# A change to a kernel

A Trainium2 kernel in raw Bass. Each change is traced through the code before it is run; then its result is given, and at the end why.

## The inputs

From the reference program:

~~~python
D_MODEL = 1024
BATCH = 1
SEQ = 1024
DEPTH = 1
DEC_BATCH = 8
DEC_SEQ = 4
PAST_LEN = 4096
PAGE_SIZE = 128
POOL_WINDOWS = (2, 4, 8, 16)
N_POOL_GROUPS = len(POOL_WINDOWS)
POOL_WIDTH = D_MODEL // 2
POOL_GROUP = POOL_WIDTH // N_POOL_GROUPS
POOL_HIST = max(POOL_WINDOWS) - 1
ATTN_GROUPS = ((128, 1), (512, 4), (2048, 16))
N_ATTN_GROUPS = len(ATTN_GROUPS)
HEAD_DIM = 64
HEADS_PER_GROUP = D_MODEL // 256
GROUP_WIDTH = HEADS_PER_GROUP * HEAD_DIM
ROPE_THETA = 10000.0
QB = 128
D_FF = 11 * D_MODEL // 4
CONV_W = 3
RMS_EPS = 1e-6
GATE_OFF = POOL_WIDTH + 3 * N_ATTN_GROUPS * GROUP_WIDTH
IN_WIDTH = GATE_OFF + 2 * D_MODEL
kernel_name = 'hybrid_pool_dilated_attn_convffn_step'
_drawn_inputs = setup_inputs
def setup_inputs(seed: int = 0) -> dict:
    key = jax.random.key(seed)
    ks = iter(jax.random.split(key, 32))
    def nrm(shape, scale):
        return scale * jax.random.normal(next(ks), shape, jnp.float32)
    wb = [min(w, PAST_LEN) for w, _ in ATTN_GROUPS]
    kvs = (DEPTH, DEC_BATCH)
    hd = (HEADS_PER_GROUP, HEAD_DIM)
    return {
        'x_prompt': nrm((BATCH, SEQ, D_MODEL), 1.0),
        'x_sample': nrm((DEC_BATCH, DEC_SEQ, D_MODEL), 1.0),
        'state_pool': nrm((DEPTH, DEC_BATCH, POOL_HIST, POOL_WIDTH), 1.0),
        'cache_k_w128': nrm(kvs + (wb[0],) + hd, 1.0),
        'cache_v_w128': nrm(kvs + (wb[0],) + hd, 1.0),
        'cache_k_w512': nrm(kvs + (wb[1],) + hd, 1.0),
        'cache_v_w512': nrm(kvs + (wb[1],) + hd, 1.0),
        'cache_k_w2048': nrm(kvs + (wb[2],) + hd, 1.0),
        'cache_v_w2048': nrm(kvs + (wb[2],) + hd, 1.0),
        'state_ffn_conv': nrm((DEPTH, DEC_BATCH, CONV_W - 1, 2 * D_FF), 1.0),
        'norm_mix_pre': 1.0 + nrm((DEPTH, D_MODEL), 0.05),
        'norm_mix_post': 1.0 + nrm((DEPTH, D_MODEL), 0.05),
        'norm_ffn_pre': 1.0 + nrm((DEPTH, D_MODEL), 0.05),
        'norm_ffn_post': 1.0 + nrm((DEPTH, D_MODEL), 0.05),
        'w_in': nrm((DEPTH, D_MODEL, IN_WIDTH), D_MODEL ** -0.5),
        'b_gate': nrm((DEPTH, 2 * D_MODEL), 0.1),
        'pool_w': nrm((DEPTH, N_POOL_GROUPS, POOL_GROUP, POOL_GROUP), POOL_GROUP ** -0.5),
        'pool_scale': 1.0 + nrm((DEPTH, POOL_WIDTH), 0.1),
        'w_branch_pool': nrm((DEPTH, POOL_WIDTH, D_MODEL), POOL_WIDTH ** -0.5),
        'w_branch_attn': nrm((DEPTH, GROUP_WIDTH, D_MODEL), GROUP_WIDTH ** -0.5),
        'w_out': nrm((DEPTH, D_MODEL, D_MODEL), D_MODEL ** -0.5),
        'ffn_w_up': nrm((DEPTH, D_MODEL, 2 * D_FF), D_MODEL ** -0.5),
        'ffn_conv_w': nrm((DEPTH, CONV_W, 2 * D_FF), CONV_W ** -0.5),
        'ffn_conv_b': nrm((DEPTH, 2 * D_FF), 0.02),
        'ffn_w_down': nrm((DEPTH, D_FF, D_MODEL), D_FF ** -0.5),
    }
def setup_inputs(seed=0):
    import zlib
    import numpy as np
    out = dict(_drawn_inputs(seed))
    spreads = {}
    factors = {'ffn_conv_b': 3.542}
    for name, (base, spread) in spreads.items():
        noise = np.random.default_rng([zlib.crc32(name.encode()), seed]).standard_normal(out[name].shape)
        drawn = base * np.exp(spread * noise) if base else spread * noise
        out[name] = __import__('jax').numpy.asarray(drawn.astype(out[name].dtype))
    for name, factor in factors.items():
        out[name] = (out[name] * factor).astype(out[name].dtype)
    return out
~~~

## The kernel

This version passes the check below. Parts that the changes do not touch are left out, as marked.

~~~python
from contextlib import ExitStack
import numpy as np
import concourse.bass as bass
from concourse import mybir
F32 = mybir.dt.float32
F32R = mybir.dt.float32r
ALU = mybir.AluOpType
ACT = mybir.ActivationFunctionType
AX_X = mybir.AxisListType.X
P = 128
D = 1024
KC = D // P
TP = 1024
NB, NT = 8, 4
TS = NB * NT
T = TP + TS
PAST = 4096
NH, DH = 4, 64
GW = NH * DH
# ... lines 20 to 26 left out
F = 2816
FC = F // P
SCALE = DH ** -0.5
EPS = 1e-6
NTILE = 9
LAST = T - P
OWN = P - TS
# ... lines 34 to 37 left out
NPAR_A, NPAR_B = 20 + 4 * FC, 4 * FC
# ... lines 39 to 49 left out
    both = np.concatenate([cos, -sin, sin], axis=1)
    rows = np.stack([first_token(g, u) + STRIDE[g] * np.arange(P) for g in range(NG) for u in range(NU)]
                    + [np.arange(LAST, T)])
# ... lines 53 to 66 left out
def build(nc, io):
    ctx = ExitStack()
    with ctx:
        def sem(name):
            return ctx.enter_context(nc.semaphore(name))
# ... lines 72 to 87 left out
        bgate, pscale, cb = cols[:, 0:16], cols[:, 16:20], cols[:, 20:20 + 2 * FC]
        taps = [cols[:, c:c + 2 * FC] for c in (NPAR_A, NPAR_A + 2 * FC, 20 + 2 * FC)]
# ... lines 90 to 94 left out
        prstd = sb("prstd", [P, 2, NTILE])
        PNAT = sb.end()
        pnat = sb("pnat", [HIST + TS, PW])
        sat = sb("sat", [TS, GW])
# ... lines 99 to 105 left out
        assert sb.end() == PNAT + 4 * D
# ... lines 107 to 120 left out
        xnat = sb("xnat", [P, NTILE, D])
# ... lines 122 to 138 left out
        xr = [sb(f"xr{s}", [P, D]) for s in range(4)]
        hn = [sb(f"hn{s}", [P, D]) for s in range(2)]
# ... lines 141 to 143 left out
        Y = X_END
# ... lines 145 to 171 left out
        gb = sb("gb", [P, D])
        junk = sb("junk", [P, D])
# ... lines 174 to 180 left out
        ba_stage = sb("ba_stage", [P, 2, D])
        ba_hi = sb("ba_hi", [P, 2, D], F32R)
        ba_lo = sb("ba_lo", [P, 2, D], F32R)
# ... lines 184 to 196 left out
        ptail = sb("ptail", [P, 4, HIST + TS])
# ... lines 198 to 211 left out
        attnT_hi = sb("attnT_hi", [P, 2, T], F32R)
        attnT_lo = sb("attnT_lo", [P, 2, T], F32R)
        wo_stage = [sb(f"wo_stage{k}", [P, D]) for k in range(4)]
        assert sb.end() <= Y
        sb = at(HT)
        wo_hi = sb("wo_hi", [P, KC, D], F32R)
        wo_lo = sb("wo_lo", [P, KC, D], F32R)
        assert sb.end() <= V
        mg_hi = [at(TW + 4 * KC * P * (3 + 2 * s))(f"mg_hi{s}", [P, KC, P], F32R) for s in range(2)]
        mg_lo = at(Z)("mg_lo", [P, KC, T], F32R)
        row = at(PNAT)("row", [P, D])
        sb = at(Z + 4 * KC * T)
        gpost = sb("gpost", [P, D])
        gb2 = sb("gb2", [P, D])
        h2_hi = at(Z)("h2_hi", [P, KC, T], F32R)
        h2_lo = at(Y)("h2_lo", [P, KC, T], F32R)
        CW_ = 2 + TP + NB * 6
        sb = at(HT)
        cext = [sb(f"cext{s}", [P, CW_]) for s in range(2)]
        cacc = [sb(f"cacc{s}", [P, T]) for s in range(2)]
        cgel = sb("cgel", [P, T])
        cact = [sb(f"cact{s}", [P, T]) for s in range(2)]
        chist = sb("chist", [P, 2, P])
        ctail = [sb(f"ctail{s}", [P, 2 + 2 * NB]) for s in range(2)]
        cnat = sb("cnat", [2 + 2 * NB, 2, P])
        sb0, sb1 = sb, at(Y)
        slots = list(enumerate((sb0, sb0, sb1, sb1)))
        wd_stage = [sb(f"wd_stage{s}", [P, D]) for s, sb in slots]
        wd_hi = [sb(f"wd_hi{s}", [P, D], F32R) for s, sb in slots]
        wd_lo = [sb(f"wd_lo{s}", [P, D], F32R) for s, sb in slots]
        as_stage = [sb(f"as_stage{s}", [P, 3 * P]) for s, sb in slots]
        as_hi = [sb(f"as_hi{s}", [P, 3 * P], F32R) for s, sb in slots]
# ... lines 244 to 250 stand in the diff
        PS = ctx.enter_context(nc.psum_tensor("PS", [P, 8, 512], F32))
        zs = nc.dram_tensor("zs", (NG, TS, QKV), F32, kind="Internal").ap()
        zv = nc.dram_tensor("zv", (NG - 1, TP, GW), F32, kind="Internal").ap()
        os_ = nc.dram_tensor("os", (NG, TP, OW), F32, kind="Internal").ap()
        ats = nc.dram_tensor("ats", (TS * NH, DH), F32, kind="Internal").ap()
        acts = nc.dram_tensor("acts", (F, T), F32, kind="Internal").ap()
        xp, xs = io["x_prompt"][0], io["x_sample"].rearrange("b t d -> (b t) d")
        w_in = io["w_in"][0].rearrange("(k p) n -> p k n", p=P)
        w_bp = io["w_branch_pool"][0].rearrange("(k p) n -> p k n", p=P)
        w_ba = io["w_branch_attn"][0].rearrange("(k p) n -> p k n", p=P)
        w_out = io["w_out"][0].rearrange("(k p) n -> p k n", p=P)
        w_up = io["ffn_w_up"][0].rearrange("(k p) n -> p k n", p=P)
        w_dn = io["ffn_w_down"][0].rearrange("(k p) n -> k p n", p=P)
        yp, ys = io["y_prompt"][0], io["y_sample"].rearrange("b t d -> (b t) d")
        caches = [(io[f"cache_k_w{w}"][0].rearrange("b w h d -> b w (h d)"),
                   io[f"cache_v_w{w}"][0].rearrange("b w h d -> b w (h d)")) for w, _ in WINDOWS]
        outs = {(n, g, s): io[f"{n}{WINDOWS[g][0]}_{s}"][0].rearrange("b w h d -> b w (h d)")
                for n in "kv" for g in range(NG) for s in "ps"}
        def rows_of(dram, g, u):
            if g == 0:
                return dram[u * P:u * P + P, :]
            if g == 1:
                return dram.rearrange("(n p r) c -> n r p c", p=P, r=4)[u % 2, u // 2]
            return dram.rearrange("(p r) c -> r p c", r=8)[u]
        def tokens(x, g, u, k):
            if u == NU:
                return x[:, k, LAST:T]
            t0, step = first_token(g, u), STRIDE[g]
            if step == 1:
                return x[:, k, t0:t0 + P]
            return x[:, k, t0:t0 + step * (P - 1) + 1:step]
        def stored(g, u):
# ... lines 283 to 296 left out
        def tile_of(n):
            return (TP, TS) if n == 8 else (n * P, P)
# ... lines 299 to 381 left out
        s_exp = sem("s_exp")
        s_pT_out = sem("s_pT_out")
        sv_in = [sem(f"sv_in{g}") for g in range(NG)]
        s_pv = sem("s_pv")
        s_oT = sem("s_oT")
        ats_out = sem("ats_out")
        wo_hi_done = sem("wo_hi_done")
        wo_lo_done = sem("wo_lo_done")
        mg_hi_done = sem("mg_hi_done")
        mg_done = sem("mg_done")
        o_mm = sem("o_mm")
        o_ss = sem("o_ss")
        o_rms = sem("o_rms")
        o_step = sem("o_step")
        o_x2 = sem("o_x2")
        chist_in = sem("chist_in")
        chist_t = sem("chist_t")
        cedge = sem("cedge")
        conv0 = [sem(f"conv0{s}") for s in range(2)]
        conv_step = sem("conv_step")
        conv_done = [sem(f"conv_done{s}") for s in range(2)]
        gelu_done = sem("gelu_done")
        act_ready = sem("act_ready")
        act_out = [sem(f"act_out{s}") for s in range(2)]
        ctail_done = sem("ctail_done")
        ctail_t = sem("ctail_t")
        cnat_done = sem("cnat_done")
        cnat_out = sem("cnat_out")
        wd_in = [sem(f"wd_in{s}") for s in range(4)]
        wd_hi_done = sem("wd_hi_done")
        wd_lo_done = sem("wd_lo_done")
        wd_used = sem("wd_used")
        f_mm = sem("f_mm")
# ... lines 415 to 421 stand in the diff
        NPAIR = PAIR_UP + FC
        N_STATE = 2 * NG + 1 + NB
        N_CACHE = 2 * NG * NB + 1
        block = ctx.enter_context(nc.Block())
        @block.sync
        def _(sp):
            def load_x(a):
                lo, hi = ((0, 2), (2, 4), (4, 8))[a]
                rows = xp[lo * P:hi * P].rearrange("(n p) d -> p n d", p=P)
                sp.dma_start(xnat[:, lo:hi, :], rows).then_inc(x_in[a], 16)
            def load_xr(n):
                if n >= 4:
                    sp.wait_ge(hn_ready[0], n - 3)
                if n < 8:
                    sp.dma_start(xr[n % 4][:, :], xp[n * P:n * P + P]).then_inc(xr_in[n % 4], 16)
                else:
                    sp.dma_start(xr[0][0:OWN, :], xp[LAST:TP]).then_inc(xr_in[0], 16)
                    sp.dma_start(xr[0][OWN:P, :], xs).then_inc(xr_in[0], 16)
            def load_qw(g, part, k):
                q, width = g * 16 + 8 * part + k, (GW, 2 * GW)[part]
                c0 = PW + g * QKV + (2 * GW, 0)[part]
                need(sp, qw_lo, q - 3)
                sp.dma_start(qw_stage[k % 4][:, 0:width], w_in[:, k, c0:c0 + width]).then_inc(qw_in[k % 4], 16)
            load_xr(0)
            load_xr(1)
            for k in range(4):
                load_qw(0, 0, k)
            load_xr(2)
            load_xr(3)
            for k in range(4, KC):
                load_qw(0, 0, k)
            load_xr(4)
            load_xr(5)
# ... lines 455 to 552 left out
            def load_ga(i):
                for a in range(2):
                    c0 = GATE + D + (2 * i + a) * P
# ... lines 556 to 577 left out
            sp.dma_start(xnat[0:TS, 8, :], xs).then_inc(x_in[2], 16)
# ... lines 579 to 582 left out
                load_tw(q + 1, 1, w_up[:, :, bass.ds(f * P + F, P)], KC)
            def load_history(f):
                sp.wait_ge(chist_t, f)
                sp.dma_start(chist[0:2 * NB, :, :], ch[:, bass.ds(f, 1)].rearrange("r o a p -> r (o a) p")).then_inc(chist_in, 16)
            load_up(0)
            sp.wait_ge(pool_set, 2)
            load_history(0)
            def shift(dst, src):
                sp.dma_start(dst, src).then_inc(cache_out, 16)
            with sp.Fori(0, NB) as b:
                for a, name in ((0, "k"), (1, "v")):
                    load_up(b * 2 + (a + 1))
                    load_history(b * 2 + (a + 1))
                    for g, (w, _) in enumerate(WINDOWS):
                        shift(outs[name, g, "s"][bass.ds(b, 1), 0:w - NT, :], caches[g][a][bass.ds(b, 1), NT:w, :])
            shift(io["pool_s"][0, :, 0:HIST - NT, :], io["state_pool"][0, :, NT:HIST, :])
            with sp.Fori(2 * NB, FC - 1) as f:
                load_up(f + 1)
                load_history(f + 1)
            def load_down(q):
                G, f = DOWN[q]
                slot, c0 = q % NWD, 3 * P * G
                wide = min(3 * P, T - c0)
                if q >= NWD:
                    sp.wait_ge(wd_lo_done, q - NWD + 1)
                if G == 0:
                    sp.wait_ge(act_out[f % 2], 16 * (f // 2 + 1))
                sp.dma_start(wd_stage[slot][:, :], w_dn[f]).then_inc(wd_in[slot], 16)
                sp.dma_start(as_stage[slot][:, 0:wide], acts[f * P:f * P + P, c0:c0 + wide]).then_inc(wd_in[slot], 16)
            load_down(0)
            load_down(1)
            for s in range(2):
                sp.wait_ge(tp_done[s], NPAIR)
# ... lines 616 to 625 stand in the diff
            for s in range(4):
                sp.wait_ge(vn_out[s], vn_stored(2, NU))
            sp.wait_ge(state_out, 16 * N_STATE)
            sp.wait_ge(cache_out, 16 * N_CACHE)
            sp.wait_ge(cnat_out, 32 * FC)
        @block.gpsimd
        def _(pool):
            pool.memset(eps[:, :], EPS).then_inc(pool_set, 1)
            def store_v(g, u):
                pool.wait_ge(v_ready, g * NTILE + u + 1)
                if u == NU:
                    pool.dma_start(zs[g, :, 2 * GW:QKV], vsm[OWN:P, :]).then_inc(zsm_out, 16)
                elif g == 0:
                    pool.dma_start(outs["v", 0, "p"][0], vr[u][:, :]).then_inc(v_out, 16)
                else:
                    pool.dma_start(zv[g - 1, u * P:u * P + P, :], vnat[u % 4][:, :]).then_inc(vn_out[u % 4], 16)
                    if g == 2 or u >= 4:
                        r0 = u * P if g == 2 else (u - 4) * P
                        pool.dma_start(outs["v", g, "p"][0, r0:r0 + P, :], vnat[u % 4][:, :]).then_inc(vn_out[u % 4], 16)
            def store_qk(g, j):
                pool.wait_ge(rope_done, g * NTILE + j + 1)
                if j == 0:
                    pool.dma_start(zs[g, :, 0:2 * GW], zr[0][OWN:P, :]).then_inc(zsm_out, 16)
                else:
                    pool.dma_start(keep_rows(outs["k", g, "p"][0], g, j - 1), zr[j % 3][:, GW:2 * GW]).then_inc(zr_out[j % 3], 16)
            def store_attn(g, u):
                n = g * NU + u
                pool.wait_ge(a_out, n + 1)
                pool.dma_start(rows_of(os_[g], g, u), ost[n % 4][:, :]).then_inc(ost_out[n % 4], 16)
            def sample_product(g, b):
                n = g * NB + b
                pool.wait_ge(sk_in[n % 2], 32 * (n // 2 + 1))
                k = kt[n % 2][:, 0:1, :].to_broadcast([P, NT, GW]) if g == 0 else kt[n % 2][:, :, :]
                pool.tensor_tensor(qb[n % 2][:, :, :], k, qb[n % 2][:, :, :], ALU.mult).then_inc(s_prod, 1)
# ... lines 660 to 666 left out
            for g in range(NG):
                for n in range(NTILE):
                    if g or n >= NU - 1:
                        store_v(g, n)
                    if g and n % 2 and n < NU:
                        beat(g - 1, 9 + n // 2)
                for j in range(NTILE):
                    beat(g, j)
            for j in range(9, 13):
                beat(NG - 1, j)
            def state(dst, src):
                pool.dma_start(dst, src).then_inc(state_out, 16)
            pool.wait_ge(zsm_out, 32 * NG)
            for g, (w, _) in enumerate(WINDOWS):
                for a, name in ((1, "k"), (2, "v")):
                    state(outs[name, g, "s"][:, w - NT:w, :],
                          zs[g, :, a * GW:(a + 1) * GW].rearrange("(b t) c -> b t c", t=NT))
            pool.wait_ge(p_nat, 1)
            state(io["pool_p"][0, 0], pnat[0:HIST, :])
            for b in range(NB):
                state(io["pool_s"][0, b, HIST - NT:HIST, :], pnat[HIST + NT * b:HIST + NT * (b + 1), :])
            pool.wait_ge(s_oT, 2)
            pool.dma_start(ats, oacc[:, :]).then_inc(ats_out, 16)
            pool.wait_ge(o_mm, 9 + 2)
            pool.memset(chist[:, :, :], 0.0).then_inc(pool_set, 1)
            with pool.Fori(0, FC // 2) as i:
                for s in range(2):
                    f = i * 2 + s
                    pool.wait_ge(act_ready, f + 1)
                    pool.dma_start(acts[bass.ds(f * P, P), :], cact[s][:, :]).then_inc(act_out[s], 16)
                    pool.wait_ge(cnat_done, f + 1)
                    cp = io["conv_p"][0, 0].rearrange("i (a f p) -> i f a p", a=2, p=P)
                    cs = io["conv_s"][0].rearrange("b i (a f p) -> (b i) f a p", a=2, p=P)
# ... lines 700 to 709 stand in the diff
                pe.nop().then_inc(s, n)
            for s in ht_turned:
                credit(s, 2)
            credit(s_pv, 3)
            credit(o_mm, 2)
            def turn_tile(u, tiles, n, s, bank):
                pe.wait_ge(hn_ready[u], n + 1)
                pe.wait_ge(ht_done[u], n + 1)
                for c in range(KC):
                    last = pe.transpose(PS[:, bank + c // 4, (c % 4) * P:(c % 4 + 1) * P],
                                        tiles[s][:, c * P:(c + 1) * P], ident[:, :])
                last.then_inc(ht_turned[u], 1)
            def v_slot(g, n):
                bank = n % 2
                if n >= 2:
                    pe.wait_ge(v_ready, g * NTILE + n - 1)
                else:
                    need(pe, rope_done, g * NTILE - 1 + n)
                if g == 0:
                    pe.wait_ge(ht_done[0], n + 1 + 2)
                for k in range(KC):
                    if n == 0:
                        pe.wait_ge(qw_lo, g * 16 + k + 1)
                    for i, (x, w) in enumerate(((hT_hi, wv_hi), (hT_hi, wv_lo), (hT_lo, wv_hi))):
                        last = pe.matmul(PS[:, bank, 0:GW], tokens(x, 0, n, k), w[:, k, :],
                                         start=(k == 0 and i == 0), stop=(k == KC - 1 and i == 2))
                last.then_inc(v_done, 1)
            def qk_slot(g, j):
                bank = (j + 1) % 2
                if j >= 2:
                    pe.wait_ge(rope_done, g * NTILE + j - 1)
                else:
                    pe.wait_ge(v_ready, g * NTILE + 8 + j)
# ... lines 743 to 761 left out
            def score_unit(g, u):
# ... lines 763 to 765 left out
                for h in range(NH):
                    c, hh = divmod(h, 2)
                    half = slice(hh * DH, hh * DH + DH)
# ... lines 769 to 828 left out
            def channels(pair, s, kc, x_hi, x_lo, free, copied, between=None, first=None):
                bank = 3 * s if first is None else first
                pe.wait_ge(tw_lo_done, pair * 2 + (s + 1 + 2))
# ... lines 832 to 879 left out
            for m in range(4):
                last = pe.transpose(PS[0:HIST + TS, 7, m * P:(m + 1) * P], ptail[:, m, :], ident[:, :])
# ... lines 882 to 915 left out
            def turn_sample():
                pe.wait_ge(s_rows_in, 16 * (NG * NH + 2 * NT * NH + 1))
                pe.wait_ge(c_lo, 4 + 1)
                for c in range(2):
                    last = pe.transpose(PS[:, 7, c * TS:(c + 1) * TS], sat[:, c * P:(c + 1) * P], ident[0:TS, 0:TS])
# ... lines 921 to 947 left out
            def out_tile(n):
                t0, rows = tile_of(n)
# ... lines 950 to 962 left out
            def turn_out(n):
                rows, bank = tile_of(n)[1], 6 if n == 8 else 4 + 2 * (n % 2)
# ... lines 965 to 992 left out
                last.then_inc(tp_done[0], 1)
            def up(f, first=False):
                if first:
                    up_first()
                pe.wait_ge(chist_in, f * 16 + 16)
                pe.wait_ge(cedge, f)
                for a in range(2):
                    last = pe.transpose(PS[:, 6, a * P:(a + 1) * P], chist[:, a, :], ident[:, :])
                last.then_inc(chist_t, 1)
                if not first:
                    channels(f + PAIR_UP, 0, KC, h2_hi, h2_lo, conv0[0], f, first=3)
                if not first:
                    turn_tails(f - 1)
                channels(f + PAIR_UP, 1, KC, h2_hi, h2_lo, conv0[1], f, first=0)
            up(0, True)
            up(1)
            with pe.Fori(2, FC) as f:
                up(f)
            turn_tails(FC - 1)
            pe.wait_ge(conv0[0], FC)
            pe.wait_ge(conv0[1], FC)
            pe.wait_ge(cnat_done, FC)
            for G in range(3):
                tiles = [(3 * G + x, (3 * G + x) % 4, x * P) for x in range(3)]
                def part(f, n, pair, t0):
                    slot, rows = (G * FC + f) % NWD, tile_of(n)[1]
                    for j, (x, w) in enumerate(((as_hi, wd_hi), (as_hi, wd_lo), (as_lo, wd_hi))):
                        for b in range(2):
                            mm = pe.matmul(PS[0:rows, 2 * pair + b, :], x[slot][:, t0:t0 + rows], w[slot][:, b * 512:(b + 1) * 512],
                                           start=(f == 0 and j == 0), stop=(f == FC - 1 and j == 2))
                    return mm
                for f in range(FC - LATE):
                    pe.wait_ge(wd_lo_done, G * FC + f + 1)
# ... lines 1026 to 1031 stand in the diff
                    for f in range(FC - LATE, FC):
                        pe.wait_ge(wd_lo_done, G * FC + f + 1)
                        mm = part(f, n, pair, t0)
                        if n % 3 == 2:
                            mm.then_inc(wd_used, 1)
                        elif f == FC - 1:
                            mm.then_inc(f_mm, 1)
        @block.scalar
        def _(act):
            def credit(s, n):
                act.nop().then_inc(s, n)
            credit(ss_done, 1)
            credit(sig_done, 1)
            def split_turned(u, n):
                t0, c0 = (TP, OWN) if n == 8 else (n * P, 0)
                bank = 2 + 2 * u + 2 * (n % 2)
                act.wait_ge(ht_turned[u], n + 1 + 2)
                act.activation(hT_hi[:, :, t0:t0 + P - c0],
                               PS[:, bank:bank + 2, :].rearrange("p b (c t) -> p (b c) t", t=P)[:, :, c0:P],
                               ACT.Copy).then_inc(ht_hi[u], 1)
            act.dma_start(ident[:, :], io["c_ident"]).then_inc(ident_in, 16)
            act.dma_start(gb[:, :], io["norm_mix_pre"][0].partition_broadcast(P)).then_inc(gain_in, 16)
            for dst, src in ((mask[:, :], io["c_mask"].rearrange("p b k -> p (b k)")), (smask[:, :], io["c_smask"]), (count[:, :, :], io["c_count"]),
                             (par_a[0:16, :], io["b_gate"][0].rearrange("(j p) -> j p", p=P)),
                             (par_a[16:20, :], io["pool_scale"][0].rearrange("(j p) -> j p", p=P)),
                             (par_a[20:20 + 2 * FC, :], io["ffn_conv_b"][0].rearrange("(j p) -> j p", p=P)),
                             (par_a[20 + 2 * FC:NPAR_A, :], io["ffn_conv_w"][0, 2].rearrange("(j p) -> j p", p=P)),
                             (par_b[:, :], io["ffn_conv_w"][0, 0:2].rearrange("a (j p) -> (a j) p", p=P))):
                act.dma_start(dst, src).then_inc(const_in, 16)
            def square(n):
                act.wait_ge(xr_in[n % 4], 16 * (n // 4 + 1 + (n == 8)))
                act.wait_ge(ss_done, n + 1)
                act.activation(junk[:, :], xr[n % 4][:, :], ACT.Square, accum_out=ss[:, 0, n:n + 1]).then_inc(ss_done, 1)
                act.wait_ge(ss_done, n + 2)
                act.activation(rms[:, 0, n:n + 1], ss[:, 0, n:n + 1], ACT.Sqrt, bias=eps[:, 0:1], scale=1.0 / D)\
                   .then_inc(rms_done[0], 1)
            def split_qw(g, part, k):
                width, dst = ((GW, wv_hi), (2 * GW, wqk_hi))[part]
                act.wait_ge(qw_in[k % 4], g * 64 + 16 * (2 * part + k // 4 + 1))
                if k == 0:
                    need(act, (v_done, qk_done)[part], g * NTILE)
                act.activation(dst[:, k, :], qw_stage[k % 4][:, 0:width], ACT.Copy).then_inc(qw_hi, 1)
# ... lines 1074 to 1132 left out
            def split_tw(pair, s, kc):
                act.wait_ge(tw_in[s], pair * 16 + 16)
                act.wait_ge(tp_done[s], pair)
                act.activation(tw_hi[s][:, 0:kc, :], tw_stage[s][:, 0:kc, :], ACT.Copy).then_inc(tw_hi_done, 1)
            def pool_ext(m):
# ... lines 1138 to 1143 left out
                act.activation(pext[:, 16 + 2 * BW:16 + TP], PS[:, 3 * s + 2, 0:BW - TS], ACT.Copy)
                act.activation(pext[:, 16 + TP:EW].rearrange("p (b t) -> p b t", t=20)[:, :, 16:20],
                               PS[:, 3 * s + 2, BW - TS:BW].rearrange("p (b t) -> p b t", t=NT), ACT.Copy)
                act.activation(pext[:, 16 + TP:EW].rearrange("p (b t) -> p b t", t=20)[:, :, 1:16],
                               PS[:, 6, m * P:m * P + NB * HIST].rearrange("p (b t) -> p b t", t=HIST), ACT.Copy)
                act.activation(ptail[:, m, :], PS[:, 3 * s + 2, BW - TS - HIST:BW], ACT.Copy).then_inc(p_ext, 1)
# ... lines 1150 to 1198 left out
            act.activation(pnat[:, :], PS[0:HIST + TS, 7, :], ACT.Copy).then_inc(p_nat, 1)
# ... lines 1200 to 1237 left out
            act.activation(attnT_hi[:, :, TP:T], PS[:, 7, 0:2 * TS].rearrange("p (c t) -> p c t", c=2), ACT.Copy).then_inc(c_hi, 1)
# ... lines 1239 to 1244 left out
            def split_merged(n):
                t0, rows = tile_of(n)
                act.wait_ge(o_mm, n + 1)
                act.activation(mg_hi[n % 2][:, :, 0:rows], merged[:, :, t0:t0 + rows], ACT.Copy).then_inc(mg_hi_done, 1)
            def post_norm(n):
                rows = tile_of(n)[1]
# ... lines 1251 to 1255 left out
                act.activation(row[0:rows, :], PS[0:rows, 2 * (n % 2):2 * (n % 2) + 2, :].rearrange("p b n -> p (b n)"), ACT.Square,
                               accum_out=pss[0:rows, 0, n:n + 1]).then_inc(o_ss, 1)
                act.wait_ge(o_ss, n + 1)
                act.activation(prms[0:rows, 0, n:n + 1], pss[0:rows, 0, n:n + 1], ACT.Sqrt, bias=eps[0:rows, 0:1],
                               scale=1.0 / D).then_inc(o_rms, 1)
            def pre_norm(n):
                rows = tile_of(n)[1]
                act.wait_ge(o_x2, n + 1 + 2)
                act.activation(row[0:rows, :], xnat[0:rows, n, :], ACT.Square, accum_out=ss[0:rows, 1, n:n + 1]).then_inc(ss_done, 1)
                act.wait_ge(ss_done, n + 1 + 10)
                act.activation(rms[0:rows, 1, n:n + 1], ss[0:rows, 1, n:n + 1], ACT.Sqrt, bias=eps[0:rows, 0:1],
                               scale=1.0 / D).then_inc(rms_done[1], 1)
            def out_turned(n):
                t0, rows = tile_of(n)
# ... lines 1270 to 1293 left out
            def split_down(q):
# ... lines 1295 to 1297 left out
                if q >= NWD:
                    act.wait_ge(wd_used, q - NWD + 1)
                act.activation(wd_hi[slot][:, :], wd_stage[slot][:, :], ACT.Copy)
                act.activation(as_hi[slot][:, 0:wide], as_stage[slot][:, 0:wide], ACT.Copy).then_inc(wd_hi_done, 1)
            def up(f, last):
                for a in range(2):
# ... lines 1304 to 1312 left out
                    act.activation(cext[a][:, 2 + 2 * BW:2 + TP], PS[:, bank + 2, 0:BW - TS], ACT.Copy)
                    act.activation(cext[a][:, 2 + TP:CW_].rearrange("p (b t) -> p b t", t=6)[:, :, 2:6],
                                   PS[:, bank + 2, BW - TS:BW].rearrange("p (b t) -> p b t", t=NT), ACT.Copy)
                    act.activation(ctail[a][:, 0:2], PS[:, bank + 2, BW - TS - 2:BW - TS], ACT.Copy)
                    act.activation(ctail[a][:, 2:2 + 2 * NB].rearrange("p (b t) -> p b t", t=2),
                                   PS[:, bank + 2, BW - TS:BW].rearrange("p (b t) -> p b t", t=NT)[:, :, 2:4], ACT.Copy)\
# ... lines 1319 to 1321 left out
                    act.activation(cacc[a][:, :], PS[:, bank:bank + 3, 0:BW], ACT.Identity,
                                   scale=taps[2][:, bass.ds(f + a * FC, 1)], bias=cb[:, bass.ds(f + a * FC, 1)])\
# ... lines 1324 to 1332 left out
            with act.Fori(1, FC - 1) as f:
                up(f, False)
            up(FC - 1, True)
            for G in range(3):
                for q in range(G * FC + 2, min((G + 1) * FC + 2, len(DOWN))):
                    split_down(q)
                for x in range(3):
                    n = 3 * G + x
                    pair = n % 4
                    if x < 2:
                        act.wait_ge(f_mm, 2 * G + x + 1)
                    else:
                        act.wait_ge(wd_used, (G + 1) * FC)
                    rows = tile_of(n)[1]
                    act.activation(fjunk[0:rows, :], PS[0:rows, 2 * pair:2 * pair + 2, :].rearrange("p b n -> p (b n)"), ACT.Square,
                                   accum_out=pss[0:rows, 1, n:n + 1]).then_inc(o_ss, 1)
                    act.wait_ge(o_ss, 9 + n + 1)
                    act.activation(prms[0:rows, 1, n:n + 1], pss[0:rows, 1, n:n + 1], ACT.Sqrt, bias=eps[0:rows, 0:1],
                                   scale=1.0 / D).then_inc(o_rms, 1)
        @block.vector
        def _(dve):
# ... lines 1354 to 1362 left out
            def reciprocals(u, part, lo, hi):
                dve.wait_ge(rms_done[u], part)
                dve.reciprocal(rstd[:, u, lo:hi], rms[:, u, lo:hi]).then_inc(rstd_done[u], 1)
                dve.wait_ge(rstd_done[u], part)
            def scale(u, n, tiles, gain):
                dve.wait_ge(ht_turned[u], n + 1)
                dve.scalar_tensor_tensor(tiles[n % 2][:, :], xr[n % 4][:, :] if u == 0 else xnat[:, n, :], rstd[:, u, n:n + 1], gain[:, :],
                                         ALU.mult, ALU.mult).then_inc(hn_ready[u], 1)
# ... lines 1371 to 1380 left out
            def low_qw(g, part, k):
                width, hi, lo = ((GW, wv_hi, wv_lo), (2 * GW, wqk_hi, wqk_lo))[part]
                dve.wait_ge(qw_hi, g * 16 + 8 * part + k + 1)
                dve.tensor_tensor(lo[:, k, :], qw_stage[k % 4][:, 0:width], hi[:, k, :].bitcast(F32),
                                  ALU.subtract).then_inc(qw_lo, 1)
            def rotate(g, j):
# ... lines 1387 to 1397 left out
                dve.tensor_tensor(rt1[:, :].rearrange("p (h c) -> p h c", c=32), z.rearrange("p (h c) -> p h c", c=32),
                                  rope[:, row:row + 1, 0:32].to_broadcast([P, 16, 32]), ALU.mult).then_inc(rope_part, 1)
                halves = z.rearrange("p (h a c) -> p h a c", a=2, c=32)
                rot = rt2[:, :].rearrange("p (h a c) -> p h a c", a=2, c=32)
                for a in range(2):
                    dve.tensor_tensor(rot[:, :, a, :], halves[:, :, 1 - a, :],
                                      rope[:, row:row + 1, 32 + 32 * a:64 + 32 * a].to_broadcast([P, 8, 32]),
                                      ALU.mult).then_inc(rope_part, 1)
                dve.wait_ge(rope_part, 3 * (slot + 1))
                dve.tensor_tensor(zr[j % 3][:, :], rt1[:, :], rt2[:, :], ALU.add).then_inc(rope_done, 1)
            def maxima(g, u):
# ... lines 1409 to 1415 left out
                add = mask[:, 2 * P:3 * P] if g == 2 else mask[:, lo:2 * P]
                for h in range(NH):
                    c, hh = divmod(h, 2)
                    last = dve.tensor_tensor_reduce(Pm[:, h, lo:2 * P], PS[:, 3 + hh, 2 * c * P + lo:2 * (c + 1) * P], add,
                                                    1.0, -3.0e38, ALU.add, ALU.max, ost[n % 4][:, GW + h:GW + h + 1])
# ... lines 1421 to 1423 left out
                dve.tensor_scalar(negm[:, :], ost[n % 4][:, GW:GW + NH], -SCALE, None, ALU.mult).then_inc(a_negm, 1)
# ... lines 1425 to 1435 left out
            def sample_scores(g, b):
                n = g * NB + b
                dve.wait_ge(s_prod, n + 1)
                dve.tensor_reduce(sct[:, g, b * (NT * NH):(b + 1) * (NT * NH)],
                                  qb[n % 2][:, :, :].rearrange("p t (h d) -> p (t h) d", d=DH), AX_X, ALU.add)\
# ... lines 1441 to 1470 left out
            def low_tw(pair, s, kc):
                dve.wait_ge(tw_hi_done, pair * 2 + (s + 1))
# ... lines 1473 to 1502 left out
            def pool_tile(m):
# ... lines 1504 to 1506 left out
                while w < POOLS[m]:
                    dst = bufs[0]
                    step(dve.tensor_tensor(dst[:, 2 * w - 1:EW], src[:, 2 * w - 1:EW], src[:, w - 1:EW - w], ALU.add))
                    src, bufs, w = dst, bufs[::-1], 2 * w
                step(dve.tensor_tensor(src[:, 16:32], src[:, 16:32], count[:, m, :], ALU.mult))
                low_tw(*((1, 0, KC), (1, 1, KC), (PAIR_GP, 0, KC), (PAIR_GP, 1, 4))[m])
                step(dve.scalar_tensor_tensor(zp[:, 0:TP], src[:, 16:16 + TP], 1.0 / w, pext[:, 16:16 + TP],
                                              ALU.mult, ALU.subtract))
                tail = [x[:, 16 + TP:EW].rearrange("p (b t) -> p b t", t=20)[:, :, 16:20] for x in (src, pext)]
                dve.scalar_tensor_tensor(zp[:, TP:T].rearrange("p (b t) -> p b t", t=NT), tail[0], 1.0 / w, tail[1],
                                         ALU.mult, ALU.subtract).then_inc(p_zp, 1)
# ... lines 1518 to 1520 left out
            def pool_scaled(m):
                bank = (3, 0, 3, 3)[m]
                dve.wait_ge(p_out_hi, m + 1)
                dve.scalar_tensor_tensor(poolT_lo[:, m, :].rearrange("p (b t) -> p b t", b=NBLK),
                                         PS[:, bank:bank + 3, 0:BW], pscale[:, m:m + 1],
                                         poolT_hi[:, m, :].rearrange("p (b t) -> p b t", b=NBLK).bitcast(F32),
                                         ALU.mult, ALU.subtract).then_inc(p_out_lo, 1)
# ... lines 1528 to 1533 left out
            sstep(dve.tensor_tensor(sq[:, 0:NT, :], snew[:, :, 0, :], srow[:, 0, 0:1, :].to_broadcast([P, NT, DH]), ALU.mult))
            sstep(dve.tensor_tensor(sq[:, NT:NT + 2, :], srow[:, 1:3, 1, :], srow[:, 1:3, 0, :], ALU.mult))
            sstep(dve.tensor_reduce(S_[:, NG * P:NK], sq[:, :, :], AX_X, ALU.add))
            sstep(dve.tensor_tensor(S_[:, NG * P:NG * P + NT], S_[:, NG * P:NG * P + NT], smask[:, P:P + NT], ALU.add))
            dve.wait_ge(s_turned, 1)
            sstep(dve.tensor_tensor(S_[:, 0:P], PS[:, 7, 0:P], smask[:, 0:P], ALU.add))
            sstep(dve.tensor_copy(S_[:, P:NG * P], PS[:, 7, P:NG * P]))
            sstep(dve.tensor_reduce(smx[:, :], S_[:, :], AX_X, ALU.max))
            dve.tensor_scalar(snm[:, :], smx[:, :], -SCALE, None, ALU.mult).then_inc(s_negm, 1)
            dve.wait_ge(s_exp, 1)
            sstep(dve.reciprocal(srd[:, :], sden[:, :]))
            sstep(dve.tensor_scalar(oacc[:, :], snew[:, 0, 1, :], P_[:, NG * P:NG * P + 1], None, ALU.mult))
            for n in range(1, NT + 2):
                v = snew[:, n, 1, :] if n < NT else srow[:, n - NT + 1, 2, :]
                sstep(dve.scalar_tensor_tensor(oacc[:, :], v, P_[:, NG * P + n:NG * P + n + 1], oacc[:, :], ALU.mult, ALU.add))
# ... lines 1549 to 1554 left out
            def gated(j, last):
# ... lines 1556 to 1560 left out
                dve.tensor_tensor(merged[:, bass.ds(j, 1), :].rearrange("p a (b t) -> p (a b) t", b=NBLK), PS[:, 3:6, 0:BW],
                                  sg[:, :].rearrange("p (b t) -> p b t", b=NBLK), ALU.mult).then_inc(merge_done, 1)
            NSTEP = 10
            def combine(n):
# ... lines 1565 to 1576 left out
                step(dve.tensor_tensor(cwt[:, :, :], ce[:, :, :], den, ALU.mult))
                step(dve.tensor_tensor(ctot[:, :], cwt[:, 0, :], cwt[:, 1, :], ALU.add))
                step(dve.tensor_tensor(ctot[:, :], ctot[:, :], cwt[:, 2, :], ALU.add))
                step(dve.reciprocal(ctot[:, :], ctot[:, :]))
                step(dve.tensor_tensor(cwt[:, :, :], ce[:, :, :], ctot[:, :].unsqueeze(1).to_broadcast([P, NG, NH]), ALU.mult))
                for g in range(NG):
                    part = dve.tensor_tensor(cnum[:, g, :].rearrange("p (h d) -> p h d", d=DH),
                                             ct[:, g, 0:GW].rearrange("p (h d) -> p h d", d=DH),
                                             cwt[:, g, :].unsqueeze(2).to_broadcast([P, NH, DH]), ALU.mult)
                step(part)
                step(dve.tensor_tensor(cnum[:, 0, :], cnum[:, 0, :], cnum[:, 1, :], ALU.add))
                step(dve.tensor_tensor(cnum[:, 0, :], cnum[:, 0, :], cnum[:, 2, :], ALU.add))
# ... lines 1589 to 1599 left out
            sstep(dve.tensor_tensor(oT[:, :], PS[0:DH, 6, P:2 * P], oT[:, :], ALU.add))
            dve.tensor_tensor(oT[:, :], PS[0:DH, 6, 2 * P:3 * P], oT[:, :], ALU.add).then_inc(s_oT, 1)
# ... lines 1602 to 1606 left out
            def gated_attn(j):
# ... lines 1608 to 1610 left out
                dve.tensor_tensor(g[:, :].rearrange("p (b t) -> p b t", b=NBLK), PS[:, bank:bank + 3, 0:BW],
                                  g[:, :].rearrange("p (b t) -> p b t", b=NBLK), ALU.mult).then_inc(ba_used, 1)
                dve.wait_ge(ba_used, j + 1)
                dve.tensor_tensor(merged[:, j, :], merged[:, j, :], g[:, :], ALU.add).then_inc(sum_done, 1)
# ... lines 1615 to 1619 left out
            sstep(dve.tensor_tensor(oacc[:, :], PS[:, 6, NG * P:NG * P + DH], oacc[:, :], ALU.add))
            dve.tensor_scalar(oacc[:, :], oacc[:, :], srd[:, 0:1], None, ALU.mult).then_inc(s_oT, 1)
# ... lines 1622 to 1629 left out
            dve.tensor_tensor(attnT_lo[:, :, TP:T], PS[:, 7, 0:2 * TS].rearrange("p (c t) -> p c t", c=2),
# ... lines 1631 to 1651 left out
            def low_merged(n):
                t0, rows = tile_of(n)
# ... lines 1654 to 1656 left out
            def residual(n):
                rows = tile_of(n)[1]
                dve.wait_ge(o_rms, n + 1)
                dve.reciprocal(prstd[0:rows, 0, n:n + 1], prms[0:rows, 0, n:n + 1]).then_inc(o_step, 1)
                dve.wait_ge(o_step, n * 2 + 1)
                dve.scalar_tensor_tensor(row[0:rows, :], PS[0:rows, 2 * (n % 2):2 * (n % 2) + 2, :].rearrange("p b n -> p (b n)"),
                                         prstd[0:rows, 0, n:n + 1], gpost[0:rows, :], ALU.mult, ALU.mult).then_inc(o_step, 1)
                dve.wait_ge(o_step, n * 2 + 2)
                dve.tensor_tensor(xnat[0:rows, n, :], xnat[0:rows, n, :], row[0:rows, :], ALU.add).then_inc(o_x2, 1)
            def renorm(n):
                rows = tile_of(n)[1]
# ... lines 1668 to 1670 left out
                dve.scalar_tensor_tensor(row[0:rows, :], xnat[0:rows, n, :], rstd[0:rows, 1, n:n + 1], gb2[0:rows, :],
                                         ALU.mult, ALU.mult).then_inc(hn_ready[1], 1)
            def out_turned(n):
                t0, rows = tile_of(n)
# ... lines 1675 to 1706 left out
            def conv(f, last):
                for a in range(2):
# ... lines 1709 to 1718 left out
                        edge.then_inc(cedge, 1)
                        dve.wait_ge(cedge, f + 1)
                    dve.wait_ge(conv0[a], f + 1)
                    if a == 0:
                        dve.wait_ge(gelu_done, f)
                    for j, (tap, lag) in enumerate(((1, 1), (0, 0))):
                        w = taps[tap][:, bass.ds(f + a * FC, 1)]
                        dve.scalar_tensor_tensor(acc[:, 0:TP], e[:, lag:lag + TP], w, acc[:, 0:TP], ALU.mult, ALU.add)
                        ins = dve.scalar_tensor_tensor(samples(acc[:, TP:T], NT), samples(e[:, 2 + TP:CW_], 6)[:, :, lag:lag + NT],
                                                       w, samples(acc[:, TP:T], NT), ALU.mult, ALU.add)
                        if j == 0:
                            ins.then_inc(conv_step, 1)
                            dve.wait_ge(conv_step, f * 2 + (a + 1))
                        else:
                            ins.then_inc(conv_done[a], 1)
            def up(i, s, last=False):
                f = i * 2 + s
                conv(f, last)
                dve.wait_ge(gelu_done, f + 1)
                dve.wait_ge(conv_done[1], f + 1)
                dve.wait_ge(act_out[s], i * 16)
                dve.tensor_tensor(cact[s][:, :], cgel[:, :], cacc[1][:, :], ALU.mult).then_inc(act_ready, 1)
            up(0, 0)
            up(0, 1)
            with dve.Fori(1, FC // 2 - 1) as i:
                up(i, 0)
                up(i, 1)
            up(FC // 2 - 1, 0)
            up(FC // 2 - 1, 1, True)
            dve.wait_ge(gain_in, 64)
            for G in range(3):
                for q in range(G * FC + 2, min((G + 1) * FC + 2, len(DOWN))):
                    low_down(q)
# ... lines 1752 to 1766 stand in the diff
        _OUT += [(f"{_n}{_w}_p", (1, 1, min(_w, TP), NH, DH)), (f"{_n}{_w}_s", (1, NB, _w, NH, DH))]
_OUT += [("conv_p", (1, 1, 2, 2 * F)), ("conv_s", (1, NB, 2, 2 * F))]
def kernel(**inputs):
    import concourse.bacc as bacc
    from concourse.bass_utils import run_bass_kernel_spmd
    nc = bacc.Bacc("TRN2", target_bir_lowering=False, num_devices=1)
    arrays = {name: np.ascontiguousarray(a) for name, a in {**inputs, **constants()}.items()}
    io = {name: nc.dram_tensor(f"in_{name}", a.shape, mybir.dt.from_np(a.dtype), kind="ExternalInput").ap()
          for name, a in arrays.items()}
    io.update({name: nc.dram_tensor(f"out_{name}", shape, F32, kind="ExternalOutput").ap() for name, shape in _OUT})
    build(nc, io)
    r = run_bass_kernel_spmd(nc, [{f"in_{name}": a for name, a in arrays.items()}], core_ids=[0])
    return tuple(r.results[0][f"out_{name}"] for name, _ in _OUT)
~~~

## The check

Each version is built for the chip and then run in the instruction-level simulator with its race detector on. The run must end, and the outputs must be finite and agree with the reference within bounds. A version can fail by a data race, a semaphore race, a deadlock, NaN or inf, wrong values, a read of memory that it has not written, or a refusal by the build. The simulator fills memory that was never written with NaN and refuses most reads of bytes that still belong to an earlier tile.

## Change 1, to the kernel above

~~~diff
--- before.py
+++ after.py
@@ -244,7 +244,7 @@
         as_lo = [sb(f"as_lo{s}", [P, 3 * P], F32R) for s, sb in slots]
         gfin = sb1("gfin", [P, D])
         fjunk = sb1("fjunk", [P, D])
-        ytmp = [sb1(f"ytmp{s}", [P, D]) for s in range(2)]
+        ytmp = [sb1(f"ytmp{s}", [P, D]) for s in range(3)]
         assert sb0.end() <= V
         NWD, LATE = 4, 2
         DOWN = [(G, f) for G in range(3) for f in range(FC)]
@@ -415,7 +415,7 @@
         f_step = sem("f_step")
         f_free = sem("f_free")
         y_ready = sem("y_ready")
-        y_out = [sem(f"y_out{s}") for s in range(2)]
+        y_out = [sem(f"y_out{s}") for s in range(3)]
         state_out = sem("state_out")
         cache_out = sem("cache_out")
         PAIR_GP, PAIR_GA, PAIR_UP = 2, 10, 14
@@ -616,10 +616,19 @@
             load_down(2)
             load_down(3)
             sp.dma_start(gfin[:, :], io["norm_ffn_post"][0].partition_broadcast(P)).then_inc(gain_in, 16)
+            def store_y(n):
+                sp.wait_ge(y_ready, n + 1)
+                dst, part = (ys, slice(0, TS)) if n == 8 else (yp[n * P:n * P + P], slice(0, P))
+                sp.dma_start(dst, ytmp[n % 3][part, :]).then_inc(y_out[n % 3], 16)
             for q in range(NWD, len(DOWN)):
                 load_down(q)
-            for s in range(2):
-                sp.wait_ge(y_out[s], 16 * (5 if s == 0 else 4))
+                if q % FC == 8 and q > FC:
+                    for x in range(3):
+                        store_y(3 * (q // FC - 1) + x)
+            for n in range(6, NTILE):
+                store_y(n)
+            for s in range(3):
+                sp.wait_ge(y_out[s], 16 * 3)
             for s in range(3):
                 sp.wait_ge(zr_out[s], zr_stored(2 * NTILE + 6 + s))
             sp.wait_ge(v_out, 16)
@@ -700,10 +709,6 @@
                     pool.dma_start(cp[:, bass.ds(f, 1)].rearrange("r o a p -> r (o a) p"), cnat[0:2, :, :]).then_inc(cnat_out, 16)
                     pool.dma_start(cs[:, bass.ds(f, 1)].rearrange("r o a p -> r (o a) p"), cnat[2:2 + 2 * NB, :, :])\
                         .then_inc(cnat_out, 16)
-            for n in range(NTILE):
-                pool.wait_ge(y_ready, n + 1)
-                dst, part = (ys, slice(0, TS)) if n == 8 else (yp[n * P:n * P + P], slice(0, P))
-                pool.dma_start(dst, ytmp[n % 2][part, :]).then_inc(y_out[n % 2], 16)
         @block.tensor
         def _(pe):
             def credit(s, n):
@@ -1026,6 +1031,7 @@
                     for n, pair, t0 in tiles:
                         if f == 0 and n >= 4:
                             pe.wait_ge(f_free, n - 3)
+                            pe.wait_ge(o_ss, 9 + n - 3)
                         mm = part(f, n, pair, t0)
                     mm.then_inc(wd_used, 1)
                 for n, pair, t0 in tiles:
@@ -1752,15 +1758,21 @@
                 for x in range(3):
                     n = 3 * G + x
                     pair = n % 4
+                    rows = tile_of(n)[1]
+                    if x < 2:
+                        dve.wait_ge(f_mm, 2 * G + x + 1)
+                    else:
+                        dve.wait_ge(wd_used, (G + 1) * FC)
+                    if G:
+                        dve.wait_ge(y_out[x], 16 * G)
+                    dve.tensor_tensor(ytmp[x][0:rows, :], PS[0:rows, 2 * pair:2 * pair + 2, :].rearrange("p b n -> p (b n)"),
+                                      gfin[0:rows, :], ALU.mult).then_inc(f_free, 1)
                     dve.wait_ge(o_rms, 9 + n + 1)
-                    rows = tile_of(n)[1]
                     dve.reciprocal(prstd[0:rows, 1, n:n + 1], prms[0:rows, 1, n:n + 1]).then_inc(f_step, 1)
                     dve.wait_ge(f_step, n + 1)
-                    dve.wait_ge(y_out[n % 2], 16 * (n // 2))
-                    dve.scalar_tensor_tensor(ytmp[n % 2][0:rows, :], PS[0:rows, 2 * pair:2 * pair + 2, :].rearrange("p b n -> p (b n)"),
-                                             prstd[0:rows, 1, n:n + 1], gfin[0:rows, :], ALU.mult, ALU.mult).then_inc(f_free, 1)
                     dve.wait_ge(f_free, n + 1)
-                    dve.tensor_tensor(ytmp[n % 2][0:rows, :], ytmp[n % 2][0:rows, :], xnat[0:rows, n, :], ALU.add).then_inc(y_ready, 1)
+                    dve.scalar_tensor_tensor(ytmp[x][0:rows, :], ytmp[x][0:rows, :], prstd[0:rows, 1, n:n + 1], xnat[0:rows, n, :],
+                                             ALU.mult, ALU.add).then_inc(y_ready, 1)
 _OUT = [("y_prompt", (1, TP, D)), ("y_sample", (NB, NT, D)), ("pool_p", (1, 1, HIST, PW)), ("pool_s", (1, NB, HIST, PW))]
 for _w, _ in WINDOWS:
     for _n in "kv":
~~~

### Trace

**1. The diff, hunk by hunk.**
- a) `ytmp` goes from 2 to 3 tiles of [128, 1024] F32, 4096 bytes per partition each, in `sb1` from `Y`.
- b) `y_out` goes from 2 to 3 semaphores.
- c) SP gains `store_y(n)`, called at q = 30 and q = 52 and after the loop for n = 6..8. Its final waits become 48 on each of three semaphores.
- d) GpSimd loses the output loop.
- e) PE adds `o_ss >= 9 + n - 3` at f = 0 for n >= 4.
- f) DVE first multiplies PSUM by `gfin` into `ytmp[x]`, incrementing `f_free`. It then takes the reciprocal, and one `scalar_tensor_tensor` applies rstd and adds `xnat`.

**2. Space and aliases of the third tile.** `sb1` holds six wd tiles (24576 bytes), six as tiles (6 x 1536 = 9216), `gfin` and `fjunk` (8192), then `ytmp`. It ended at Y + 50176 and now ends at Y + 54272. `assert sb0.end() <= V` concerns the other allocator. The value of `Y` and the layout beyond it are in left-out lines, so the total cannot be formed. The first write to `ytmp[2]` follows the last product of group 0, long after the up phase. Of the tensors read that late, `xnat` sits in the region before `Y = X_END`; the rest cannot all be placed. No printed line shows a clash.

**3. SP stores: which q, and can they block?** `q % FC == 8 and q > FC` with FC = 22 gives q = 30 and 52 (8 is excluded, 74 is beyond 65). At q = 30 the argument is 3 * 0 + x, tiles 0..2. At q = 52 it is tiles 3..5. The tail stores 6..8, so nine stores run in `y_ready` order.

Could SP wait at q = 30 for a tile that needs a later load? `load_down(30)` already waited for `wd_lo_done >= 27`, which is `low_down(26)`. DVE handles q = 24..45 in G = 1, after the x loop of G = 0, so `y_ready` is already 3. For q = 52, `wd_lo_done >= 49` means `low_down(48)`, which follows `y_ready` = 6. The stores hold nothing back.

**4. DVE waits on `y_out`.** G = 1 waits `y_out[x] >= 16`. DVE gets there after `low_down(45)`, whose load follows the stores at q = 30. G = 2 waits 32, supplied by the stores at q = 52 while DVE has passed q = 65. Each semaphore ends at 3 x 16 = 48, matching SP's final wait.

Can two stores in flight share one semaphore? Tile 3 + x is stored only after `y_ready`, which follows DVE's wait for tile x's full 16. At most one is in flight per semaphore, so the value 16 cannot mix transfers.

**5. The removed GpSimd loop.** It carried `y_ready >= n + 1`, now in `store_y`. The slice for n = 8 is `ytmp[2][0:32]` into `ys`, 32 rows, and DVE wrote exactly rows 0..31. No later GpSimd instruction depended on the loop.

**6. PE refilling a bank pair.** Tile n uses pair n % 4, previously tile n - 4. At n = 4: `f_free >= 1` is DVE's read of tile 0; `o_ss >= 10` is ACT's square of tile 0, since post_norm gave 9. At n = 8: `f_free >= 5` and `o_ss >= 14`, tile 4 in both. Moving `f_free` ahead of `o_rms` dropped the implied ACT order, and the added wait restores it. PE does not overwrite a bank before both readers finish.

Could this circle? ACT squares tile 0 after `f_mm` = 1 and its `split_down` calls up to q = 23. `split_down(23)` needs `wd_used >= 20`, which PE supplied in G = 0. For group 1, q up to 45 needs `wd_used >= 42`, given by the 20 early increments of G = 1. No cycle.

**7. Counts for the new DVE product wait.** x = 0 and 1 wait `f_mm >= 2G + 1` and `2G + 2`; PE increments it once each for those tiles. x = 2 waits `wd_used >= 22(G + 1)`: 20 early increments plus 2 in the tile with `n % 3 == 2`, the last on its final matmul. The accumulators are complete when read.

**8. Operands and DVE hazards.** The product has one PSUM tensor (`PS`) and one SBUF tensor (`gfin`), which is legal, and its output is SBUF F32. The final instruction has two SBUF tensors and a [rows, 1] scalar, all from partition 0. `f_free >= n + 1` orders the product's write before its read, and `f_step >= n + 1` orders the reciprocal. The output equals in0 element for element. The arithmetic is (z * gain) * rstd + x, the same up to rounding. `gain_in >= 64` still precedes the first read of `gfin`.

**9. The two readers of one bank pair.** For tile 0, ACT does `act.wait_ge(f_mm, 2 * G + x + 1)` and then Square of `PS[0:rows, 2 * pair:2 * pair + 2, :]`. DVE now does the same `f_mm` wait and then `dve.tensor_tensor(ytmp[x]..., PS[0:rows, 2 * pair:2 * pair + 2, :]...)`. Is there an edge between them? Before, `dve.wait_ge(o_rms, 9 + n + 1)` stood ahead of DVE's PSUM read, and `o_rms` comes after ACT's `o_ss`. That wait now stands after the product. `y_out` is not waited on at G = 0 and says nothing of ACT's current tile. ACT waits on nothing from DVE's product either.

So for n = 0, banks 0 and 1, all four quadrants, both engines are released by one increment. Each streams 1024 elements, about a microsecond, so the reads can overlap. The Trainium skill's "PSUM — Partial Sum Buffer" states that ScalarE and VectorE on the same bank and quadrant at once raise a collision, two reads included, with wrong data for the readers. The same holds for n = 4 (banks 0, 1) and n = 8 (quadrant 0). The new `o_ss` wait is on PE and does not order ACT against DVE.

**10. Weighing.** Stores, counts, slot reuse and PE refill all close. The unseen end of `sb1` is a smaller doubt. The one unordered pair is ACT's Square against DVE's product in one PSUM bank, from tile 0 on. It is a read against a read, so finite correct values in a simulator remain conceivable if the detector ignores such pairs. By the hardware rule it is a bank conflict that nothing orders. The forecast is a data race of the PSUM bank kind, first met at tile 0 of the down projection.

Verdict before the run: it fails with a data race (chance of passing: 36 in 100).

### Result

The version failed with a data race.

~~~text
PsumBankConflict: PSUM bank conflict (core 0): Activation READ(PS) and the earlier DVE READ(PS) both use PSUM bank 0, partitions 0-31, and nothing orders them: the earlier instruction is DVE instruction #1095 and engine Activation is only synchronized with DVE instructions through #1090.
Prior Instruction I-10544 : DVE TensorTensor wait:S[f_mm]>=1 out=[dt.float32@ytmp0_222_set:[[1024, 128], [1, 1024]]] in=[dt.float32@PS_set:[[4096, 128], [1, 1024]], dt.float32@gfin_220_set:[[1024, 128], [1, 1024]]] op=AluOpType.mult  update:S[f_free]++1
Current Instruction I-8785 : ACT Activation wait:S[f_mm]>=1 out=[dt.float32@fjunk_221_set:[[1024, 128], [1, 1024]], dt.float32@pss_57_set+9:[[18, 128], [1, 1]]] in=[dt.float32@PS_set:[[4096, 128], [1, 1024]], 0, 1, 0] func=ActivationFunctionType.Square  update:S[o_ss]++1
~~~

## Trying a fix

Step 9 found this: DVE's TensorTensor and ACT's Square both wait only `f_mm >= 1`, then read bank 0, partitions 0-31. The repair must order every tile's two reads; an `o_ss` wait before DVE's product does so and still keeps that product ahead of `o_rms`.

~~~diff
--- before.py
+++ after.py
@@ -1766,4 +1766,5 @@
                     if G:
                         dve.wait_ge(y_out[x], 16 * G)
+                    dve.wait_ge(o_ss, 9 + n + 1)
                     dve.tensor_tensor(ytmp[x][0:rows, :], PS[0:rows, 2 * pair:2 * pair + 2, :].rearrange("p b n -> p (b n)"),
                                       gfin[0:rows, :], ALU.mult).then_inc(f_free, 1)
~~~

`post_norm` leaves `o_ss` at 9, so `9 + n + 1` is reached exactly by ACT's Square of tile n; all nine product reads then follow the Squares. ACT's Square needs nothing from DVE's product of that tile, and the old `o_rms` wait was later in the same ACT chain, so no cycle appears. Remaining doubts are whether the third `ytmp` tile overlaps something in left-out layout lines, and a fault hidden behind the first stop. Both weigh little against a pass. Chance of passing: 88 in 100.

The patched version passed the check.

The run confirms that DVE's product, placed behind `o_ss >= 9 + n + 1`, leaves no fault that the check reports; the patched version was not run on a chip. The patch cures the fault and gives up only the overlap of the product with ACT's Square of the same tile. DVE's `f_mm`/`wd_used` branch and PE's `pe.wait_ge(o_ss, 9 + n - 3)` stay in and now look redundant.

## Why change 1 failed

The rule is that two engines may not use one PSUM bank and quadrant at once, reads included. It comes from the Trainium skill's "PSUM — Partial Sum Buffer" page, and the message agrees. In the kernel before the change, `dve.wait_ge(o_rms, 9 + n + 1)` stood ahead of DVE's PSUM read and placed it after ACT's Square. That page gives a collision error and wrong data for overlapping reads, so a run on a chip could end in that error with wrong data whenever the two reads overlap.

The trace in hindsight. Step 9 decided it and holds: it found two readers released by one `f_mm` increment and the `o_rms` wait now behind the product. Its banks 0 and 1 contain the reported bank.

Recounted: `sb1` grows from Y + 50176 to Y + 54272; `store_y` runs at q = 30 and 52; `o_ss` is 10 once tile 0 is squared and 14 once tile 4 is.

Step 2 rested on left-out lines (`Y` and the layout after it). The patched version keeps three `ytmp` tiles and passed, which settles that doubt for the check. Step 10's doubt whether the detector reports a read against a read is settled by the message: it does.

To carry over. When a change moves a PSUM read or write ahead of the wait that placed it after another engine's access, look for a remaining edge between the two engines on that bank and quadrant, even if both only read. A shared wait on the matmul orders each reader after TensorE, not the readers against each other.
